# A change to a kernel

A Trainium2 kernel in Tile for eight cores. Each change is traced through the code before it is run; then its result is given, and at the end why.

## The inputs

From the reference program:

~~~python
D_MODEL = 1024
BATCH = 1
SEQ = 2048
DEPTH = 1
ATT_HEADS = 8
ATT_KV_HEADS = 2
HEAD_DIM = 64
ATT_WIDTH = ATT_HEADS * HEAD_DIM
KV_WIDTH = ATT_KV_HEADS * HEAD_DIM
IDX_HEADS = 8
IDX_DIM = 64
TOPK_MAX = 256
Q_BLOCK = 128
ROPE_THETA = 500000.0
ROPE_FRACTION = 4
HG_HEADS = 4
HG_KDIM = 128
HG_VDIM = 128
HG_FWIDTH = HG_HEADS * HG_KDIM
HG_WIDTH = HG_HEADS * HG_VDIM
CHUNK = 64
MIX_WIDTH = ATT_WIDTH + HG_WIDTH
D_FF = ((-(-8 * D_MODEL // 3) + 255) // 256) * 256
NORM_EPS = 1e-6
IN_SPLITS = (ATT_WIDTH, KV_WIDTH, KV_WIDTH, IDX_HEADS * IDX_DIM, IDX_DIM, IDX_HEADS,
             HG_FWIDTH, HG_FWIDTH, HG_WIDTH, HG_WIDTH)
IN_WIDTH = sum(IN_SPLITS)
kernel_name = "hymba_dsa_hgrn2_sandwich_layer"
_drawn_inputs = setup_float32
def setup_float32(seed: int = 0) -> dict:
    key = jax.random.key(0)
    ks = jax.random.split(key, 13)
    f32 = jnp.float32
    def w(k, shape, fan_in):
        return jax.random.normal(k, shape, f32) * (fan_in ** -0.5)
    def gain(k, shape):
        return 1.0 + 0.02 * jax.random.normal(k, shape, f32)
    return {
        "x": jax.random.normal(ks[0], (BATCH, SEQ, D_MODEL), f32),
        "norm_pre_mix": gain(ks[1], (DEPTH, D_MODEL)),
        "w_in": w(ks[2], (DEPTH, D_MODEL, IN_WIDTH), D_MODEL),
        "w_out": w(ks[3], (DEPTH, MIX_WIDTH, D_MODEL), MIX_WIDTH),
        "norm_post_mix": gain(ks[4], (DEPTH, D_MODEL)),
        "hg_lower_bound": jax.random.normal(ks[5], (DEPTH + 1, HG_FWIDTH), f32),
        "hg_out_norm": gain(ks[6], (DEPTH, HG_WIDTH)),
        "norm_pre_ffn": gain(ks[7], (DEPTH, D_MODEL)),
        "w_gate": w(ks[8], (DEPTH, D_MODEL, D_FF), D_MODEL),
        "w_up": w(ks[9], (DEPTH, D_MODEL, D_FF), D_MODEL),
        "w_down": w(ks[10], (DEPTH, D_FF, D_MODEL), D_FF),
        "norm_post_ffn": gain(ks[11], (DEPTH, D_MODEL)),
    }
def setup_float32(seed=0):
    import zlib
    import numpy as np
    out = dict(_drawn_inputs(seed))
    spreads = {}
    factors = {'norm_post_mix': 3.496,
     'hg_out_norm': 3.459,
     'norm_pre_ffn': 3.443,
     'norm_post_ffn': 4.894}
    for name, (base, spread) in spreads.items():
        noise = np.random.default_rng([zlib.crc32(name.encode()), seed]).standard_normal(out[name].shape)
        drawn = base * np.exp(spread * noise) if base else spread * noise
        out[name] = __import__('jax').numpy.asarray(drawn.astype(out[name].dtype))
    for name, factor in factors.items():
        out[name] = (out[name] * factor).astype(out[name].dtype)
    return out
def setup_inputs():
    return {k: jnp.asarray(v).astype(jnp.bfloat16) for k, v in setup_float32(0).items()}
~~~

## The kernel

This version passes the check below.

~~~python
from statistics import NormalDist
import numpy as np
import ml_dtypes
import concourse.bass as bass
from concourse import mybir
FP = mybir.dt.float32
BF = mybir.dt.bfloat16
AF = mybir.ActivationFunctionType
OP = mybir.AluOpType
NB, J, R = 16, 16, 8
D, DFF, NF = 1024, 2816, 22
EPS = 1e-6
NITER = 7
OV = (12.0, 4.0)
NR = 6
CQ, CK, CV, CQI, CKI, CWI, CHQ, CHF, CHI, CHG = 0, 512, 640, 768, 1280, 1344, 1352, 1864, 2376, 2888
def input_shard_spec():
    return {}
def _tables():
    i = np.arange(256)
    b, j = i // 16, i % 16
    half = 8
    inv = 500000.0 ** (-np.arange(half, dtype=np.float32) / half)
    inv = inv.astype(np.float32)
    cs = np.zeros((8, 128, 2, 256), np.float32)
    cs[:, :, 0, :] = 1.0
    small = np.zeros((8, 128, 32), np.float32)
    small[:, :, 16:16 + NITER] = 2.0 ** -(np.arange(NITER) + 1)
    sel = np.zeros((8, 128, 128), np.float32)
    for r in range(8):
        t = (128 * b + 16 * r + j).astype(np.float32)
        ang = (t[None, :] * inv[:, None]).astype(np.float32)
        c, s = np.cos(ang), np.sin(ang)
        for base in (0, 64):
            cs[r, base:base + 8, 0] = c
            cs[r, base + 8:base + 16, 0] = c
            cs[r, base:base + 8, 1] = s
            cs[r, base + 8:base + 16, 1] = -s
        for T in range(2):
            tq = t[T * 128:(T + 1) * 128]
            n = 1024.0 * (T + 1)
            small[r, :, T] = tq
            kp = np.minimum(n - (tq + 1) + 256, n - 1)
            small[r, :, 2 + T] = np.sqrt(kp / (n - kp)) * 1.002 + 1e-3
            small[r, :, 4 + T] = np.sqrt((n - 256) / 256.0) * 1.002 + 1e-3
            nv = tq + 1
            pr = np.clip(1 - 256 / nv, 1e-3, 1 - 1e-3)
            z = np.array([NormalDist().inv_cdf(float(v)) for v in pr])
            kap = np.sqrt(2 * np.pi) * np.exp(z * z / 2) / nv
            small[r, :, 24 + T] = z
            small[r, :, 26 + T] = kap
            for i_, o_ in enumerate(OV):
                small[r, :, 28 + 2 * T + i_] = -kap * (256 + o_)
            small[r, :, 6 + T] = (tq >= 256).astype(np.float32)
            small[r, :, 8 + T] = np.where(tq >= 256, 0.0, -1e29)
        h, sh = r % 4, r // 4
        small[r, :, 10 + h] = 1.0
        for q in range(64):
            sel[r, sh * 64 + q, q] = 1.0
            sel[r, sh * 64 + q, 64 + q] = 1.0
    rot = np.zeros((128, 128), np.float32)
    for base in (0, 64):
        for d in range(8):
            rot[base + d, base + d + 8] = 1.0
            rot[base + d + 8, base + d] = 1.0
    cb = np.zeros((128, 4, 128), np.float32)
    cb[:, 0] = np.eye(128)
    cb[:, 1] = rot
    cb[:, 2] = 1.0
    return cs, small, sel.astype(ml_dtypes.bfloat16), cb.astype(ml_dtypes.bfloat16)
def kernel(tc, ins, outs):
    nc = tc.nc
    V, A, PE, G, SY = nc.vector, nc.scalar, nc.tensor, nc.gpsimd, nc.sync
    groups = [list(range(8))]
    out = outs[0]
    cs_np, small_np, sel_np, cb_np = _tables()
    t_cs = nc.inline_tensor(cs_np, name="tabcs")
    t_small = nc.inline_tensor(small_np, name="tabsmall")
    t_sel = nc.inline_tensor(sel_np, name="tabsel")
    t_cb = nc.inline_tensor(cb_np, name="tabcb")
    cmask_np = np.triu(np.ones((32, 32), np.int32))
    t_cm = nc.inline_tensor(np.tile(cmask_np, (4, 1)).astype(np.int32), name="tabcm")
    rst_np = np.ones((128, 1024), np.float32)
    rst_np[:, ::32] = 0.0
    t_rst = nc.inline_tensor(rst_np.astype(ml_dtypes.bfloat16), name="tabrst")
    pidA = A.partition_id()
    pidS = SY.partition_id()
    x = ins["x"]
    w_in = ins["w_in"][0].rearrange("(k p) e -> p k e", p=128)
    w_out = ins["w_out"][0]
    w_gate = ins["w_gate"][0].rearrange("(k p) e -> p k e", p=128)
    w_up = ins["w_up"][0].rearrange("(k p) e -> p k e", p=128)
    w_down = ins["w_down"][0].rearrange("(f p) e -> p f e", p=128)
    import contextlib
    es = contextlib.ExitStack()
    ps = es.enter_context(tc.tile_pool(name="ps", bufs=1, space=bass.MemoryType.PSUM))
    P0 = es.enter_context(tc.tile_pool(name="p0", bufs=1))
    def b1(shape=(128, 512), dt=FP):
        return ps.tile(list(shape), dt, name="b1", tag="b1", bufs=4)
    def b2(shape=(128, 2, 512), dt=FP):
        return ps.tile(list(shape), dt, name="b2", tag="b2", bufs=2)
    xt = P0.tile([128, 2, D], BF, name="xt")
    xv = x[:, :, :].rearrange("o (b r j) d -> (o r) b j d", r=R, j=J)[bass.ds(pidA, 1)]
    for T in range(2):
        A.dma_start(out=xt[:, T, :],
                    in_=xv[:, T * 8:(T + 1) * 8].rearrange("o b j d -> (o b) j d"))
    cb = P0.tile([128, 4, 128], BF, name="cb")
    SY.dma_start(out=cb[:], in_=t_cb[:, :, :])
    ident, rot, ones = cb[:, 0, :], cb[:, 1, :], cb[:, 2, :]
    def wslice(w, a, b):
        return lambda t: SY.dma_start(out=t[:].rearrange("p (k c) -> p k c", k=8)[:, :, 0:b - a], in_=w[:, :, a:b])
    def ld_kv(t):
        v = t[:].rearrange("p (k c) -> p k c", k=8)
        SY.dma_start(out=v[:, :, 0:256], in_=w_in[:, :, CK:CQI])
        SY.dma_start(out=v[:, :, 256:328], in_=w_in[:, :, CKI:CHQ])
    def ld_wo(a):
        return lambda t: SY.dma_start(out=t[:].rearrange("p (k c) -> p k c", k=4),
                                      in_=w_out[a:a + 512].rearrange("(h p) d -> p h d", p=128))
    def ld_gu(f):
        def go(t):
            v = t[:].rearrange("p (a k c) -> p a k c", a=2, k=8)
            SY.dma_start(out=v[:, 0], in_=w_gate[:, :, f * 128:f * 128 + 256])
            SY.dma_start(out=v[:, 1], in_=w_up[:, :, f * 128:f * 128 + 256])
        return go
    def ld_dn(f):
        m = min(4, NF - f)
        return lambda t: SY.dma_start(out=t[:].rearrange("p (f c) -> p f c", f=4)[:, 0:m, :], in_=w_down[:, f:f + m, :])
    plan = [("kv", ld_kv), ("qi", wslice(w_in, CQI, CKI)), ("hq", wslice(w_in, CHQ, CHF)),
            ("hf", wslice(w_in, CHF, CHI)), ("hi", wslice(w_in, CHI, CHG)), ("q", wslice(w_in, CQ, CK)),
            ("hg", wslice(w_in, CHG, 3400))]
    plan += [("sig", lambda t: None), ("sn", lambda t: None)]
    plan += [("wo0", ld_wo(0)), ("wo1", ld_wo(512))]
    plan += [(f"gu{f}", ld_gu(f)) for f in range(0, NF, 2)]
    plan += [(f"dn{f}", ld_dn(f)) for f in range(0, NF, 4)]
    pidx_of = {nm: i for i, (nm, _) in enumerate(plan)}
    ring = []
    gates = {}
    cap = [2]
    Pr = es.enter_context(tc.tile_pool(name="wr", bufs=1))
    def fetch(upto):
        while len(ring) <= min(upto, len(plan) - 1):
            nm, fn = plan[len(ring)]
            t = Pr.tile([128, 4096], BF, name="wr_" + nm, tag="wr", bufs=NR)
            if nm in gates:
                A.copy(out=t[0:1, 0:1], in_=gates[nm])
            fn(t)
            ring.append(t)
    def W(nm, oldest=None):
        i = pidx_of[nm]
        base = pidx_of[oldest] if oldest else i
        fetch(max(i, min(base + NR - 1, cap[0])))
        return ring[i]
    gpre = P0.tile([128, 2, 8], BF, name="gpre")
    hgn = P0.tile([128, 4], BF, name="hgn")
    hlb = P0.tile([128, 2, 4], BF, name="hlb")
    with nc.allow_non_contiguous_dma("gains by partition"):
        A.dma_start(out=gpre[:, 0, :], in_=ins["norm_pre_mix"][0].rearrange("(k p) -> p k", p=128))
    small = P0.tile([128, 32], FP, name="small")
    SY.dma_start(out=small[:], in_=t_small[bass.ds(pidS, 1)].rearrange("o p k -> (o p) k"))
    fetch(0)
    cs = P0.tile([128, 2, 256], FP, name="cs")
    SY.dma_start(out=cs[:], in_=t_cs[bass.ds(pidS, 1)].rearrange("o p c k -> (o p) c k"))
    fetch(2)
    selm = P0.tile([128, 128], BF, name="selm")
    SY.dma_start(out=selm[:], in_=t_sel[bass.ds(pidS, 1)].rearrange("o p k -> (o p) k"))
    with nc.allow_non_contiguous_dma("gains by partition"):
        SY.dma_start(out=gpre[:, 1, :], in_=ins["norm_pre_ffn"][0].rearrange("(k p) -> p k", p=128))
        SY.dma_start(out=hgn[:], in_=ins["hg_out_norm"][0].rearrange("(h p) -> p h", p=128))
        SY.dma_start(out=hlb[:], in_=ins["hg_lower_bound"].rearrange("l (h p) -> p l h", p=128))
    cm = P0.tile([128, 32], mybir.dt.int32, name="cm")
    SY.dma_start(out=cm[:], in_=t_cm[:, :])
    rst = P0.tile([128, 1024], BF, name="rst")
    SY.dma_start(out=rst[:], in_=t_rst[:, :])
    nhalf = P0.tile([128, 8], FP, name="nhalf")
    G.memset(nhalf[:], -0.5)
    phalf = P0.tile([128, 1], FP, name="phalf")
    G.memset(phalf[:], 0.5)
    def rstd_of(ssq, n, eps, width, nm):
        m = P0.tile([128, width], FP, name=nm + "_m")
        V.tensor_scalar(out=m[:], in0=ssq, scalar1=1.0 / n, scalar2=eps, op0=OP.mult, op1=OP.add)
        rs = P0.tile([128, width], FP, name=nm + "_r")
        G.tensor_tensor(out=rs[:], in0=m[:], in1=nhalf[:, 0:width], op=OP.pow)
        return rs
    gat = P0.tile([128, R, 768], BF, name="gat")
    qT = P0.tile([128, 4, 256], BF, name="qT")
    qiT = P0.tile([128, 4, 256], BF, name="qiT")
    wi = P0.tile([128, 2, 8], FP, name="wi")
    gg = P0.tile([128, 4, 256], BF, name="gg")
    recv = P0.tile([128, R, 768], BF, name="recv")
    ro = [P0.tile([128, R, 128], BF, name=f"ro{T}") for T in range(2)]
    gatI = gat[:, :, 512:768]
    gatK = gat[:, :, 0:512]
    CC = tc.collective(replica_groups=groups, shared_outs=[gat[:], recv[:], ro[0][:], ro[1][:]], sems=5)
    cc = CC.__enter__()
    attT = P0.tile([128, 4, 256], BF, name="attT")
    hgT = P0.tile([128, 4, 256], BF, name="hgT")
    lbs = P0.tile([128, 4], FP, name="lbs")
    Pidx = tc.tile_pool(name="pidx", bufs=1, reuse_waits="tile")
    pidx = Pidx.__enter__()
    S = [pidx.tile([128, 1024 * (T + 1)], FP, name=f"S{T}") for T in range(2)]
    mq = [pidx.tile([128, 1024 * (T + 1)], BF, name=f"mq{T}") for T in range(2)]
    Kt = pidx.tile([128, NB, 128], BF, name="Kt")
    Vt = pidx.tile([128, NB, 128], BF, name="Vt", tag="selT", bufs=1)
    Pl = tc.tile_pool(name="pl", bufs=1, reuse_waits="tile")
    pl = Pl.__enter__()
    h2T = pl.tile([128, 8, 256], BF, name="h2T")
    gB = pl.tile([128, 2, D], BF, name="gB")
    SY.dma_start(out=gB[:, 0, :], in_=ins["norm_post_mix"][0:1, :].partition_broadcast(128).rearrange("p o d -> p (o d)"))
    SY.dma_start(out=gB[:, 1, :], in_=ins["norm_post_ffn"][0:1, :].partition_broadcast(128).rearrange("p o d -> p (o d)"))
    Pin = tc.tile_pool(name="pin", bufs=1, reuse_waits="tile")
    pin = Pin.__enter__()
    def wv(nm, oldest=None):
        return W(nm, oldest)[:].rearrange("p (k c) -> p k c", k=8)
    hT = pin.tile([128, 8, 256], BF, name="hT")
    ssq = P0.tile([128, 8], FP, name="ssq")
    def norm_stat(src, ssq_col, nm):
        junk = pin_junk(nm)
        A.activation(out=junk[:], in_=src, func=AF.Square, accum_out=ssq[:, ssq_col:ssq_col + 1])
        return rstd_of(ssq[:, ssq_col:ssq_col + 1], D, EPS, 1, nm)
    def norm_a(src, rs, nm):
        hh = pin_junk(nm + "h")
        V.tensor_scalar(out=hh[:], in0=src, scalar1=rs[:, 0:1], scalar2=None, op0=OP.mult)
        pt = b1((128, 8, 128), BF)
        for k in range(8):
            PE.transpose(pt[:, k, :], hh[:, k * 128:(k + 1) * 128], ident)
        return pt
    def norm_b(pt, T, gain, dst):
        V.tensor_tensor(out=dst[:, :, T * 128:(T + 1) * 128], in0=pt[:],
                        in1=gain.unsqueeze(2).broadcast_to([128, 8, 128]), op=OP.mult)
    def norm_T(src, T, gain, dst, rs, nm):
        norm_b(norm_a(src, rs, nm), T, gain, dst)
    jpool = [pl]
    def pin_junk(nm):
        return jpool[0].tile([128, D], BF, name="junk", tag="junk", bufs=2)
    tk = S[1]
    G.iota(tk[:], pattern=[[1, 2048]], base=0, channel_multiplier=0, allow_small_or_imprecise_dtypes=True)
    MS = tc.manual_schedule(engines={mybir.EngineType.DVE})
    MS.__enter__()
    rs1 = [norm_stat(xt[:, T, :], T, f"n1{T}") for T in range(2)]
    wkv = wv("kv")
    wki = pin.tile([128, 8, 2, 64], BF, name="wki")
    nrm = [norm_a(xt[:, T, :], rs1[T], f"n1{T}") for T in range(2)]
    for T in range(2):
        norm_b(nrm[T], T, gpre[:, 0, :], hT)
        if T == 0:
            V.tensor_copy(out=wki[:], in_=wkv[:, :, 256:320].unsqueeze(2).broadcast_to([128, 8, 2, 64]))
    for T in range(2):
        V.tensor_scalar(out=mq[T][:], in0=tk[:, 0:1024 * (T + 1)], scalar1=small[:, T:T + 1], scalar2=-1e30,
                        op0=OP.is_gt, op1=OP.mult)
    def lbs_prep():
        dl = P0.tile([128, 4], FP, name="dl")
        V.tensor_tensor(out=dl[:], in0=hlb[:, 0, :], in1=hlb[:, 1, :], op=OP.subtract)
        lbsel = P0.tile([128, 4], FP, name="lbsel")
        V.tensor_tensor(out=lbsel[:], in0=dl[:], in1=small[:, 10:14], op=OP.mult)
        V.reduce_sum(out=lbs[:, 3:4], in_=lbsel[:], axis=mybir.AxisListType.X)
        A.activation(out=lbs[:, 3:4], in_=lbs[:, 3:4], func=AF.Tanh, scale=0.5)
        V.tensor_scalar(out=lbs[:, 0:1], in0=lbs[:, 3:4], scalar1=0.25, scalar2=0.75, op0=OP.mult, op1=OP.add)
        V.tensor_scalar(out=lbs[:, 1:2], in0=lbs[:, 3:4], scalar1=-0.25, scalar2=0.25, op0=OP.mult, op1=OP.add)
    def proj(cols, ptile):
        for k in range(8):
            PE.matmul(ptile, lhsT=cols(k), rhs=hT[:, k, :], start=(k == 0), stop=(k == 7))
    def rope_a(pt):
        t1 = pin.tile([128, 2, 256], BF, name="ropet", tag="ropet", bufs=2)
        V.tensor_tensor(out=t1[:, 0, :], in0=pt, in1=cs[:, 0, :], op=OP.mult)
        V.tensor_tensor(out=t1[:, 1, :], in0=pt, in1=cs[:, 1, :], op=OP.mult)
        return t1
    def rope_p(pt):
        raw = pin.tile([128, 256], FP, name="roper", tag="roper", bufs=2)
        A.copy(out=raw[:], in_=pt)
        t1 = pin.tile([128, 2, 256], BF, name="ropet", tag="ropet", bufs=2)
        G.tensor_tensor(out=t1[:, 0, :], in0=raw[:], in1=cs[:, 0, :], op=OP.mult)
        G.tensor_tensor(out=t1[:, 1, :], in0=raw[:], in1=cs[:, 1, :], op=OP.mult)
        return t1
    def rope_b(t1, dst):
        pr = b1((128, 256))
        PE.matmul(pr[:], lhsT=ident, rhs=t1[:, 0, :], start=True, stop=False)
        PE.matmul(pr[:], lhsT=rot, rhs=t1[:, 1, :], start=False, stop=True)
        A.copy(out=dst, in_=pr[:])
    def rope(pt, dst):
        rope_b(rope_a(pt), dst)
    snd = pin.tile([128, 768], BF, name="snd")
    def gather(k, dst, src):
        n_ = cc.remote_dma_broadcast_einops(dst, src, remote_sem=cc.sems[k], repeat="R p f -> S p R f")
        cc.wait_inc(cc.sems[k], n_, acquire=[dst])
    def alltoall(k, dst, src):
        n_ = cc.remote_dma_broadcast_einops(dst, src, remote_sem=cc.sems[k], rearrange="R p S f -> S p R f")
        cc.wait_inc(cc.sems[k], n_, acquire=[dst])
    pkv = b1((128, 2, 256))
    proj(lambda k: wki[:, k].rearrange("p a c -> p (a c)"), pkv[:, 0, 0:256])
    rope(pkv[:, 0, 0:256], snd[:, 512:768])
    gather(0, gatI, snd[:, 512:768])
    gates["hf"] = snd[0:1, 512:513]
    cap[0] = 100
    lbs_prep()
    wqi = wv("qi", "kv")
    pw = b1((128, 2, 8))
    for T in range(2):
        for k in range(8):
            PE.matmul(pw[:, T, :], lhsT=hT[:, k, T * 128:(T + 1) * 128], rhs=wkv[:, k, 320:328],
                      start=(k == 0), stop=(k == 7))
    V.tensor_copy(out=wi[:], in_=pw[:])
    pend = []
    for hp in range(6):
        if hp < 4:
            pq = b1((128, 2, 256))
            proj(lambda k: wqi[:, k, 128 * hp:128 * (hp + 1)], pq[:, 0, 0:256])
            pend.append(pq)
        if 1 <= hp < 5:
            pend[hp - 1] = rope_a(pend[hp - 1][:, 0, 0:256])
        if hp >= 2:
            rope_b(pend[hp - 2], qiT[:, hp - 2, :])
    dgs = []
    for T in range(2):
        dg = pidx.tile([128, 8, 128], BF, name="dg", tag="dg", bufs=2)
        for h in range(8):
            (G if T else V).tensor_scalar(out=dg[:, h, :], in0=ident, scalar1=wi[:, T, h:h + 1], scalar2=None, op0=OP.mult)
        dgs.append(dg)
    def kv_proj():
        pk = b1((128, 2, 256))
        proj(lambda k: wkv[:, k, 0:128], pk[:, 0, 0:256])
        proj(lambda k: wkv[:, k, 128:256], pk[:, 1, 0:256])
        t1 = rope_p(pk[:, 0, 0:256])
        A.copy(out=snd[:, 256:512], in_=pk[:, 1, 0:256])
        yield
        rope_b(t1, snd[:, 0:256])
        gather(1, gatK, snd[:, 0:512])
    def q_proj():
        wqr = wv("q")
        wq = pin.tile([128, 8, 4, 2, 64], BF, name="wq")
        for a in range(2):
            G.tensor_copy(out=wq[:, :, :, a, :], in_=wqr[:, :, 256 * a:256 * a + 256].rearrange("p k (h c) -> p k h c", h=4))
        pend = []
        for hp in range(6):
            if hp < 4:
                pq = b1((128, 2, 256))
                proj(lambda k: wq[:, k, hp].rearrange("p a c -> p (a c)"), pq[:, 0, 0:256])
                pend.append((hp, pq))
            if 1 <= hp < 5:
                h_, p_ = pend[hp - 1]
                pend[hp - 1] = (h_, rope_p(p_[:, 0, 0:256]))
            if hp >= 2:
                rope_b(pend[hp - 2][1], qT[:, hp - 2, :])
            yield
    def gate_proj():
        whg = wv("hg")
        for h in range(4):
            pq = b1((128, 256))
            proj(lambda k: whg[:, k, 128 * h:128 * (h + 1)], pq[:])
            A.activation(out=gg[:, h, :], in_=pq[:], func=AF.Silu)
            G.tensor_scalar(out=gg[:, h, :], in0=gg[:, h, :], scalar1=hgh[:, h:h + 1], scalar2=None, op0=OP.mult)
            yield
    hgh = P0.tile([128, 4], FP, name="hgh")
    V.tensor_scalar(out=hgh[:], in0=hgn[:], scalar1=1.0, scalar2=None, op0=OP.mult)
    wk = [pidx.tile([128, 8], FP, name=f"wk{T}") for T in range(2)]
    steps = pidx.tile([128, 2, NITER + 1], FP, name="steps")
    mid = [pidx.tile([128, 1], FP, name=f"mid{T}") for T in range(2)]
    tau = [pidx.tile([128, 1], FP, name=f"tau{T}") for T in range(2)]
    bst = [pidx.tile([128, 2 * (T + 1), 6], FP, name=f"bn{T}") for T in range(2)]
    def index_all():
        todo = [(T, c, hp) for T in range(2) for c in range(2 * (T + 1)) for hp in range(4)]
        rls, accs = {}, {}
        for i_ in range(len(todo) + 2):
            if i_ < len(todo):
                T, c, hp = todo[i_]
                pz = b2()
                for s in range(2):
                    PE.matmul(pz[:, s, :], lhsT=qiT[64 * s:64 * s + 64, hp, T * 128:(T + 1) * 128],
                              rhs=gat[64 * s:64 * s + 64, :, 512 + 64 * c:512 + 64 * (c + 1)].rearrange(
                                  "p r (b j) -> p b r j", j=J), start=True, stop=True)
                rl = pidx.tile([128, 2, 512], BF, name="rl", tag="rl", bufs=4)
                if (i_ % 2 == 0) if T == 0 else (i_ % 3 != 1):
                    A.activation(out=rl[:], in_=pz[:], func=AF.Relu)
                else:
                    V.tensor_scalar(out=rl[:], in0=pz[:], scalar1=0.0, scalar2=None, op0=OP.max)
                rls[i_] = rl
            if i_ >= 2:
                T, c, hp = todo[i_ - 2]
                if hp == 0:
                    accs[(T, c)] = b1()
                acc = accs[(T, c)]
                for s in range(2):
                    PE.matmul(acc[:], lhsT=dgs[T][:, 2 * hp + s, :], rhs=rls[i_ - 2][:, s, :],
                              start=(hp == 0 and s == 0), stop=(hp == 3 and s == 1))
                if hp == 3:
                    V.bn_stats(out=bst[T][:, c, :], in_=acc[:])
                    V.tensor_tensor(out=S[T][:, c * 512:(c + 1) * 512], in0=acc[:],
                                    in1=mq[T][:, c * 512:(c + 1) * 512], op=OP.add)
                    if c == 2 * T + 1:
                        index_stats(T)
            yield
    def index_stats(T):
        st = bst[T]
        mv = pidx.tile([128, 2], FP, name=f"mv{T}")
        V.bn_aggr(out=mv[:], in_=st[:].rearrange("p a b -> p (a b)"))
        sd = pidx.tile([128, 4], FP, name=f"sd{T}")
        G.tensor_tensor(out=sd[:, 0:1], in0=mv[:, 1:2], in1=phalf[:], op=OP.pow)
        V.tensor_scalar(out=sd[:, 0:1], in0=sd[:, 0:1], scalar1=1.001, scalar2=1e-20, op0=OP.mult, op1=OP.add)
        V.tensor_scalar(out=sd[:, 1:2], in0=small[:, 2 + T:3 + T], scalar1=sd[:, 0:1], scalar2=None, op0=OP.mult)
        V.tensor_scalar(out=sd[:, 2:3], in0=small[:, 4 + T:5 + T], scalar1=sd[:, 0:1], scalar2=None, op0=OP.mult)
        lo, hi, A_, Ac = (wk[T][:, i:i + 1] for i in (0, 1, 2, 3))
        V.tensor_tensor(out=lo, in0=mv[:, 0:1], in1=sd[:, 1:2], op=OP.subtract)
        V.tensor_tensor(out=hi, in0=mv[:, 0:1], in1=sd[:, 2:3], op=OP.add)
        V.tensor_tensor(out=A_, in0=sd[:, 0:1], in1=small[:, 26 + T:27 + T], op=OP.mult)
        V.tensor_scalar(out=wk[T][:, 3:5], in0=small[:, 28 + 2 * T:30 + 2 * T], scalar1=sd[:, 0:1], scalar2=None, op0=OP.mult)
        V.tensor_scalar(out=mid[T][:], in0=small[:, 24 + T:25 + T], scalar1=sd[:, 0:1], scalar2=mv[:, 0:1], op0=OP.mult, op1=OP.add)
        V.tensor_scalar(out=mid[T][:], in0=mid[T][:], scalar1=lo, scalar2=hi, op0=OP.max, op1=OP.min)
    NA = (1024, 768)
    def topk(T):
        n = 1024 * (T + 1)
        na = NA[T]
        jk = mq[T]
        lo, hi, A_ = (wk[T][:, i:i + 1] for i in (0, 1, 2))
        thr = 255.75 - na / 2.0
        def count():
            cv = ca = None
            if na:
                ca = pidx.tile([128, 1], FP, name=f"ca{T}", tag=f"ca{T}", bufs=2)
                A.activation(out=jk[:, 0:na], in_=S[T][:, 0:na], func=AF.Sign, scale=-1.0, bias=mid[T][:], accum_out=ca[:])
            if na < n:
                cv = pidx.tile([128, 1], FP, name=f"cv{T}", tag=f"cv{T}", bufs=2)
                V.tensor_scalar(out=jk[:, na:n], in0=S[T][:, na:n], scalar1=mid[T][:], scalar2=None, op0=OP.is_ge,
                                op1=OP.add, accum_out=cv[:])
            return ca, cv
        def total(c):
            ca, cv = c
            if cv is None:
                return ca
            V.scalar_tensor_tensor(out=cv[:], in0=ca[:], scalar=-0.5, in1=cv[:], op0=OP.mult, op1=OP.add)
            return cv
        if na == n:
            thr, up, dn, cf = -2.0 * thr, OP.is_le, OP.is_gt, -0.5
        else:
            up, dn, cf = OP.is_ge, OP.is_lt, 1.0
        def small_tile(nm, dt=FP):
            return pidx.tile([128, 1], dt, name=f"{nm}{T}", tag=f"{nm}{T}", bufs=2)
        for k in range(len(OV) + 1):
            c = count()
            yield
            c = total(c)
            g, ng = small_tile("gi", mybir.dt.int32), small_tile("ng", mybir.dt.int32)
            V.tensor_scalar(out=g[:], in0=c[:], scalar1=thr, scalar2=None, op0=up)
            V.tensor_scalar(out=ng[:], in0=c[:], scalar1=thr, scalar2=None, op0=dn)
            V.copy_predicated(out=lo, mask=g[:], data=mid[T][:])
            V.copy_predicated(out=hi, mask=ng[:], data=mid[T][:])
            if k == len(OV):
                break
            t1, mc = small_tile("t1"), small_tile("mc")
            V.scalar_tensor_tensor(out=t1[:], in0=g[:], scalar=2 * OV[k] / cf, in1=c[:], op0=OP.mult, op1=OP.add)
            V.tensor_scalar(out=t1[:], in0=t1[:], scalar1=na / 2.0 / cf, scalar2=A_, op0=OP.add, op1=OP.mult)
            V.tensor_tensor(out=mc[:], in0=mid[T][:], in1=wk[T][:, 3 + k:4 + k], op=OP.add)
            V.scalar_tensor_tensor(out=mid[T][:], in0=t1[:], scalar=cf, in1=mc[:], op0=OP.mult, op1=OP.add)
            V.tensor_scalar(out=mid[T][:], in0=mid[T][:], scalar1=lo, scalar2=hi, op0=OP.max, op1=OP.min)
        w = small_tile("w")
        V.tensor_tensor(out=w[:], in0=hi, in1=lo, op=OP.subtract)
        V.tensor_scalar(out=steps[:, T, 0:NITER], in0=small[:, 16:16 + NITER], scalar1=w[:], scalar2=None, op0=OP.mult)
        V.tensor_tensor(out=mid[T][:], in0=lo, in1=steps[:, T, 0:1], op=OP.add)
        for k in range(NITER):
            c = count()
            yield
            c = total(c)
            g = small_tile("g")
            V.tensor_scalar(out=g[:], in0=c[:], scalar1=thr, scalar2=steps[:, T, k:k + 1], op0=up, op1=OP.mult)
            nxt = steps[:, T, min(k + 1, NITER - 1):min(k + 1, NITER - 1) + 1]
            V.tensor_scalar(out=mid[T][:], in0=g[:], scalar1=mid[T][:], scalar2=nxt, op0=OP.add, op1=OP.subtract)
        V.tensor_scalar(out=tau[T][:], in0=mid[T][:], scalar1=small[:, 6 + T:7 + T], scalar2=small[:, 8 + T:9 + T],
                        op0=OP.mult, op1=OP.add)
    def rec_proj():
        sa = pin.tile([128, 2, 4, 768], BF, name="sa")
        whq, whf, whi = wv("hq", "hq"), wv("hf", "hq"), wv("hi", "hq")
        for h in range(4):
            hc = slice(128 * h, 128 * (h + 1))
            if h % 2 == 0:
                pq = b1((128, 2, 256))
                for a in range(2):
                    proj(lambda k: whq[:, k, 128 * (h + a):128 * (h + a + 1)], pq[:, a, :])
                A.activation(out=sa[:, 0, h:h + 2, 0:256], in_=pq[:], func=AF.Silu)
                yield
            pq = b1((128, 2, 256))
            proj(lambda k: whf[:, k, hc], pq[:, 0, :])
            proj(lambda k: whi[:, k, hc], pq[:, 1, :])
            A.copy(out=sa[:, 0, h, 256:768].rearrange("p (a b) -> p a b", a=2), in_=pq[:])
            G.tensor_copy(out=sa[:, 1, h, :], in_=sa[:, 0, h, :])
            yield
        alltoall(2, recv[:], sa[:].rearrange("p s h f -> p (s h) f"))
    def tview(off, hf):
        return recv[:, :, off + hf * 128:off + hf * 128 + 128].rearrange("p r (b j) -> p b r j", j=J)
    def o4(ap):
        return ap.rearrange("p (b r j) -> p b r j", r=R, j=J)
    sig, sn = [], []
    def hgrn_prep():
        sg, sb = W("sig", "hg")[:].bitcast(FP), W("sn", "hg")[:].bitcast(FP)
        for hf in range(2):
            a, b_ = sg[:, hf * 1024:(hf + 1) * 1024], sb[:, hf * 1024:(hf + 1) * 1024]
            A.activation(out=o4(a), in_=tview(256, hf), func=AF.Tanh, scale=0.5)
            sn.append(a)
            sig.append(b_)
        yield
        A.activation(out=lbs[:, 2:3], in_=lbs[:, 1:2], func=AF.Ln, scale=2.0)
        for hf in range(2):
            A.activation(out=sig[hf], in_=sn[hf], func=AF.Ln, scale=lbs[:, 1:2], bias=lbs[:, 0:1])
        yield
    def weave(a, *others):
        for _ in a:
            for o in others:
                next(o, None)
    def drain(*gs):
        for g in gs:
            for _ in g:
                pass
    def step(g, n=1):
        for _ in range(n):
            next(g, None)
    rp, qp, gp, ia, t0, t1 = rec_proj(), q_proj(), gate_proj(), index_all(), topk(0), topk(1)
    kvp = kv_proj()
    hp_ = hgrn_prep()
    for k, _ in enumerate(ia):
        if k >= 11 and k % 3 == 2:
            step(t0)
    Vb = pidx.tile([128, NB, 2, 65], BF, name="Vb")
    G.memset(Vb[:, :, :, 64:65], 1.0)
    def vb_make():
        for dst, off in ((Vt, 256), (Kt, 0)):
            G.tensor_copy(out=dst[:].rearrange("p b (r j) -> p b r j", j=J),
                          in_=gat[:, :, off:off + 256].rearrange("p r (b j) -> p b r j", j=J))
        for q in range(2):
            pt = b1((128, 8, 128), BF)
            for b in range(8):
                PE.transpose(pt[:, b, :], Vt[:, q * 8 + b, :], ident)
            V.tensor_copy(out=Vb[:, q * 8:(q + 1) * 8, :, 0:64], in_=pt[:].rearrange("p b (g d) -> p b g d", g=2))
            yield
    vb = vb_make()
    rounds = [[rp, rp], [rp, rp], [rp, rp, rp], [kvp, kvp, qp], [qp, qp, qp, gp], [qp, qp, gp, hp_], [gp, gp, vb, vb, hp_]]
    for r in rounds:
        step(t1)
        step(t0)
        for g in r:
            step(g)
    drain(kvp, qp, rp, gp, vb, t0)
    Pin.__exit__(None, None, None)
    fetch(pidx_of["hg"] + NR)
    Ph = tc.tile_pool(name="ph", bufs=1, reuse_waits="tile")
    ph = Ph.__enter__()
    vblks = [ph.tile([128, 8, 4, 64], BF, name=f"vblk{i}") for i in range(2)]
    ablks = [ph.tile([128, 8, 128], BF, name=f"ablk{i}") for i in range(2)]
    for i in range(2):
        G.memset(vblks[i][:], 0.0)
        G.memset(ablks[i][:], 0.0)
    hvt = ph.tile([128, 8, 128], BF, name="hvt")
    hx = {}
    R0 = ph.tile([128, 64], FP, name="R0")
    G.memset(R0[:], 0.0)
    tl_ = ph.tile([128, 65], FP, name="tl_")
    G.memset(tl_[:, 0:1], 0.0)
    decs = ph.tile([128, 65], FP, name="decs")
    dz = ph.tile([128, 4, 16], FP, name="dz")
    G.memset(dz[:], 0.0)
    G.memset(decs[:, 64:65], 0.0)
    def hpre(hf):
        vblk, ablk = vblks[hf], ablks[hf]
        vdup = ph.tile([128, 8, 128], BF, name="vdup", tag="vdup", bufs=2)
        G.tensor_copy(out=hvt[:].rearrange("p b (r j) -> p b r j", j=J), in_=tview(512, hf))
        for q in range(2):
            pv = b1((128, 4, 128), FP)
            for g in range(4):
                PE.matmul(pv[:, g, :], lhsT=hvt[:, q * 4 + g, :], rhs=selm[:], start=True, stop=True)
            A.copy(out=vdup[:, q * 4:q * 4 + 4, :], in_=pv[:])
        yield
        for j in range(4):
            G.tensor_copy(out=vblk[32 * j:32 * j + 32, :, j, :], in_=vdup[32 * j:32 * j + 32, :, 0:64])
        yield
        bb = ph.tile([128, 32, 32], FP, name="bb")
        V.tensor_tensor_scan(out=bb[:].rearrange("p a b -> p (a b)"), data0=rst[:], data1=sig[hf], initial=0.0,
                             op0=OP.mult, op1=OP.add)
        yield
        bm = ph.tile([128, 32], FP, name="bm", tag="bm", bufs=2)
        V.tensor_copy(out=bm[:], in_=bb[:, :, 15])
        dd = bb
        V.tensor_tensor(out=dd[:], in0=bb[:], in1=bm[:].unsqueeze(2).broadcast_to([128, 32, 32]), op=OP.subtract)
        V.tensor_scalar(out=dd[:], in0=dd[:], scalar1=-80.0, scalar2=80.0, op0=OP.max, op1=OP.min)
        V.tensor_copy(out=tl_[:, hf * 32 + 1:hf * 32 + 33], in_=dd[:, :, 31])
        db = ph.tile([128, 32], FP, name="db", tag="db", bufs=2)
        V.tensor_tensor(out=db[:], in0=bm[:], in1=tl_[:, hf * 32:hf * 32 + 32], op=OP.add)
        A.activation(out=decs[:, hf * 32:hf * 32 + 32], in_=db[:], func=AF.Exp)
        for q in range(2):
            c0 = hf * 32 + q * 16
            V.tensor_copy(out=dz[:, hf * 2 + q, 0:15], in_=decs[:, c0 + 1:c0 + 16])
        yield
        e1 = ph.tile([128, 1024], BF, name="e1", tag="e1", bufs=2)
        e2 = ph.tile([128, 1024], BF, name="e2", tag="e2", bufs=2)
        df = dd[:].rearrange("p a b -> p (a b)")
        A.activation(out=e1[:], in_=df, func=AF.Exp)
        A.activation(out=e2[:], in_=df, func=AF.Exp, scale=-1.0, bias=lbs[:, 2:3])
        qt, kt = e1, e2
        V.tensor_tensor(out=o4(qt[:]), in0=tview(0, hf), in1=o4(e1[:]), op=OP.mult)
        V.scalar_tensor_tensor(out=kt[:], in0=sn[hf], scalar=1.0, in1=e2[:], op0=OP.subtract, op1=OP.mult)
        yield
        pkn = b1((128, 8, 128), BF)
        for g in range(8):
            PE.transpose(pkn[:, g, :], kt[:, g * 128:(g + 1) * 128], ident)
        kn = ph.tile([128, 8, 128], BF, name="kn", tag="kn", bufs=2)
        A.copy(out=kn[:], in_=pkn[:])
        for q in range(2):
            pa = b1((128, 4, 128), FP)
            for g in range(4):
                gs = slice((q * 4 + g) * 128, (q * 4 + g + 1) * 128)
                PE.matmul(pa[:, g, :], lhsT=kt[:, gs], rhs=qt[:, gs], start=True, stop=True)
            for j in range(4):
                sl = slice(32 * j, 32 * j + 32)
                V.copy_predicated(out=ablk[sl, q * 4:q * 4 + 4, sl], mask=cm[sl, :].unsqueeze(1).broadcast_to([32, 4, 32]),
                                  data=pa[sl, :, sl])
            yield
        hx[hf] = (qt, kn, vdup, vblk, ablk)
    def hstate(hf):
        qt, kn, vdup, vblk, ablk = hx[hf]
        po = b1((128, 4, 128), FP)
        so = ph.tile([128, R, 128], BF, name="so", tag="so", bufs=2)
        for q in range(2):
            gi = hf * 2 + q
            dec = ph.tile([128, 32, 16], FP, name="dec", tag="dec", bufs=1)
            G.tensor_copy(out=dec[:], in_=dz[:, gi, :].unsqueeze(1).broadcast_to([128, 32, 16]))
            Rb = ph.tile([128, 64], BF, name="Rb", tag="Rb", bufs=2)
            if gi > 0:
                V.tensor_scalar(out=R0[:], in0=R0[:], scalar1=decs[:, gi * 16:gi * 16 + 1], scalar2=None, op0=OP.mult)
                V.tensor_copy(out=Rb[:], in_=R0[:])
            Sb = ph.tile([128, 64, 16], BF, name="Sb", tag="Sb", bufs=2)
            for vh in range(2):
                vs = slice(vh * 32, vh * 32 + 32)
                pu = b1((128, 32, 16), FP)
                for g in range(4):
                    PE.matmul(pu[:, :, g * 4:(g + 1) * 4].rearrange("p v c -> p c v"),
                              lhsT=kn[:, q * 4 + g, :], rhs=vblk[:, q * 4 + g, :, vs],
                              start=True, stop=True, skip_group_check=True)
                if gi > 0:
                    V.tensor_tensor(out=pu[:, :, 0], in0=pu[:, :, 0], in1=R0[:, vs], op=OP.add)
                V.tensor_tensor_scan(out=Sb[:, vs, :].rearrange("p v c -> p (v c)"), data0=pu[:].rearrange("p v c -> p (v c)"),
                                     data1=dec[:].rearrange("p v c -> p (v c)"), initial=0.0, op0=OP.add, op1=OP.mult)
                if gi < 3:
                    V.tensor_tensor(out=R0[:, vs], in0=pu[:, :, 15], in1=Sb[:, vs, 14], op=OP.add)
                yield
            first = True
            pq_ = slice(64 * q, 64 * q + 64)
            for c in range(16):
                if gi == 0 and c == 0:
                    continue
                PE.matmul(po[pq_, c // 4, (c % 4) * 32:(c % 4) * 32 + 32],
                          lhsT=Rb[:] if c == 0 else Sb[:, :, c - 1],
                          rhs=qt[:, (q * 16 + c) * 32:(q * 16 + c + 1) * 32], start=first, stop=False,
                          skip_group_check=True)
                first = False
            for g in range(4):
                PE.matmul(po[pq_, g, :], lhsT=vdup[:, q * 4 + g, 0:64], rhs=ablk[:, q * 4 + g, :],
                          start=False, stop=(g == 3), skip_group_check=True)
            for s in range(2):
                A.mul(out=so[64 * s:64 * s + 64, :, 64 * q:64 * q + 64].rearrange("p r (b j) -> p b r j", j=J),
                      in_=po[pq_].rearrange("p b (r j) -> p b r j", j=J), mul=-0.5)
        alltoall(3 + hf, ro[hf][:], so[:])
    def finish(T):
        def oh(s):
            return ro[T][64 * s:64 * s + 64, 4 * s:4 * s + 4, :]
        sq = pidx.tile([128, 4, 128], BF, name="sq")
        for s in range(2):
            A.activation(out=sq[64 * s:64 * s + 64], in_=oh(s), func=AF.Square)
        pss = b1((128, 4))
        for h in range(4):
            PE.matmul(pss[:, h:h + 1], lhsT=sq[:, h, :], rhs=cb[:, 2, 0:1], start=True, stop=True)
        rso = rstd_of(pss[:], 128, EPS, 4, f"rso{T}")
        dgo = pidx.tile([128, 4, 128], BF, name="dgo")
        for h in range(4):
            V.tensor_scalar(out=dgo[:, h, :], in0=ident, scalar1=rso[:, h:h + 1], scalar2=None, op0=OP.mult)
        pbc = b1((128, 4, 128))
        PE.matmul(pbc[:], lhsT=ones, rhs=dgo[:], start=True, stop=True)
        tl = slice(T * 128, (T + 1) * 128)
        V.tensor_tensor(out=gg[:, :, tl], in0=pbc[:], in1=gg[:, :, tl], op=OP.mult)
        for s in range(2):
            pr_ = slice(64 * s, 64 * s + 64)
            V.tensor_tensor(out=hgT[pr_, :, tl], in0=gg[pr_, :, tl], in1=oh(s), op=OP.mult)
    def attention(T):
        n = 128 * (T + 1)
        nb = 8 * (T + 1)
        selT = pidx.tile([128, 16, 128], BF, name="selT", tag="selT", bufs=1)
        mneg = mq[T]
        V.tensor_scalar(out=mneg[:], in0=S[T][:], scalar1=tau[T][:], scalar2=-1e9, op0=OP.is_lt, op1=OP.mult)
        for q in range(nb // 8):
            pt = b1((128, 8, 128), BF)
            for b in range(8):
                PE.transpose(pt[:, b, :], mneg[:, 128 * (q * 8 + b):128 * (q * 8 + b) + 128], ident)
            V.tensor_copy(out=selT[:, q * 8:(q + 1) * 8, :], in_=pt[:])
        yield
        rc = pidx.tile([128, 2, 4], FP, name="rc")
        att = pidx.tile([128, 8, 64], BF, name="att")
        jobs = [(g, b) for g in range(2) for b in range(0, nb, 2)]
        prev = None
        pOs = {}
        for k in range(len(jobs) + 1):
            if k < len(jobs):
                g, b = jobs[k]
                lo = 64 if b - 8 * T >= 4 else 0
                m = 128 - lo
                pS = b2()
                for i_ in range(2):
                    PE.matmul(pS[:, i_, 0:4 * m].rearrange("p (h q) -> p h q", h=4),
                              lhsT=Kt[64 * g:64 * g + 64, b + i_, :],
                              rhs=qT[64 * g:64 * g + 64, :, T * 128 + lo:T * 128 + 128], start=True, stop=False)
                    PE.matmul(pS[:, i_, 0:4 * m].rearrange("p (h q) -> p h q", h=4), lhsT=ident,
                              rhs=selT[:, b + i_, lo:128].unsqueeze(1).broadcast_to([128, 4, m]), start=False, stop=True)
                Pt = pidx.tile([128, 2, 512], BF, name="Pt", tag="rl", bufs=4)
                A.activation(out=Pt[:, :, 0:4 * m], in_=pS[:, :, 0:4 * m], func=AF.Exp, scale=0.125)
            if prev is not None:
                pg_, pb, pP, plo, pm_ = prev
                if pb == 0:
                    pOs[pg_] = b1((128, 4, 65))
                pO = pOs[pg_]
                for i_ in range(2):
                    for h in range(4):
                        PE.matmul(pO[plo:128, h, :], lhsT=pP[:, i_, h * pm_:h * pm_ + pm_], rhs=Vb[:, pb + i_, pg_, :],
                                  start=(pb + i_ == 0 and h == 0), stop=(pb + i_ == nb - 1 and h == 3),
                                  skip_group_check=True)
                if pb == nb - 2:
                    V.reciprocal(out=rc[:, pg_, :], in_=pO[:, :, 64])
                    V.tensor_tensor(out=att[:, pg_ * 4:pg_ * 4 + 4, :], in0=pO[:, :, 0:64],
                                    in1=rc[:, pg_, :].unsqueeze(2).broadcast_to([128, 4, 64]), op=OP.mult)
            if k < len(jobs):
                prev = (g, b, Pt, lo, m)
                yield
        pt = b1((128, 4, 128), BF)
        for k in range(4):
            PE.transpose(pt[:, k, :], att[:, 2 * k:2 * k + 2, :].rearrange("p a d -> p (a d)"), ident)
        A.copy(out=attT[:, :, T * 128:(T + 1) * 128], in_=pt[:])
    def post_norm(pm, T, gidx, dst, col, eps, nm):
        junk = pin_junk(nm)
        A.activation(out=junk[:], in_=pm, func=AF.Square, accum_out=ssq[:, col:col + 1])
        rs = rstd_of(ssq[:, col:col + 1], D, eps, 1, nm)
        tmp = pl.tile([128, D], FP, name="pntmp", tag="pntmp", bufs=1)
        V.scalar_tensor_tensor(out=tmp[:], in0=pm, scalar=rs[:, 0:1], in1=gB[:, gidx, :], op0=OP.mult, op1=OP.mult)
        V.tensor_tensor(out=dst if dst is not None else tmp[:], in0=tmp[:], in1=xt[:, T, :], op=OP.add)
        return tmp
    def outproj(T):
        wo = [W(f"wo{a}", "wo0")[:].rearrange("p (k c) -> p k c", k=4) for a in range(2)]
        pm = b2((128, 1024))
        for c in range(2):
            for k in range(8):
                src = attT[:, k, :] if k < 4 else hgT[:, k - 4, :]
                PE.matmul(pm[:, c * 512:(c + 1) * 512], lhsT=src[:, T * 128:(T + 1) * 128],
                          rhs=wo[k // 4][:, k % 4, c * 512:(c + 1) * 512], start=(k == 0), stop=(k == 7))
        x1 = post_norm(pm[:], T, 0, None, 2 + T, EPS, f"pm{T}")
        norm_T(x1[:], T, gpre[:, 1, :], h2T, norm_stat(x1[:], 4 + T, f"n2{T}"), f"n2{T}")
        G.tensor_copy(out=xt[:, T, :], in_=x1[:])
    actA = gat[:].rearrange("p r f -> p (r f)")[:, 0:2 * NF * 128].rearrange("p (t f n) -> p t f n", t=2, f=NF)
    def ffn_up():
        for f in range(NF):
            gu = W(f"gu{f - f % 2}")[:].rearrange("p (a k c) -> p a k c", a=2, k=8)
            fc = slice((f % 2) * 128, (f % 2) * 128 + 128)
            pg = b1((128, 2, 256))
            for a in range(2):
                for k in range(8):
                    PE.matmul(pg[:, a, 0:256], lhsT=gu[:, a, k, fc], rhs=h2T[:, k, :], start=(k == 0), stop=(k == 7))
            th = pl.tile([128, 256], FP, name="th", tag="th", bufs=2)
            A.activation(out=th[:], in_=pg[:, 0, 0:256], func=AF.Silu)
            V.tensor_tensor(out=actA[:, :, f, :], in0=th[:].rearrange("p (t n) -> p t n", t=2),
                            in1=pg[:, 1, 0:256].rearrange("p (t n) -> p t n", t=2), op=OP.mult)
    ov = out[:, :, :].rearrange("o (b r j) d -> (o r) b j d", r=R, j=J)
    def ffn_down(T):
        pm = b2((128, 1024))
        for f in range(NF):
            wd = W(f"dn{f - f % 4}", "dn0")[:].rearrange("p (f c) -> p f c", f=4)
            for c in range(2):
                PE.matmul(pm[:, c * 512:(c + 1) * 512], lhsT=actA[:, T, f, :],
                          rhs=wd[:, f % 4, c * 512:(c + 1) * 512], start=(f == 0), stop=(f == NF - 1))
        post_norm(pm[:], T, 1, xt[:, T, :], 6 + T, EPS, f"pf{T}")
    def output(T):
        for c in range(2):
            ev = land[T][c]
            cl = slice(c * 512, (c + 1) * 512)
            with tc.collective(replica_groups=groups, shared_outs=[ev], sems=1, stream=f"out{c}") as co:
                (rs_,) = co.sems
                n_ = co.remote_dma_broadcast_einops(ev, xt[:, T, cl], remote_sem=rs_, repeat="R p f -> S p R f")
                co.wait_inc(rs_, n_, acquire=[ev])
            for r in range(R):
                (SY if r % 2 else A).dma_start(out=ov[r, T * 8:(T + 1) * 8, :, cl], in_=ev[:, r, :])
    def chain(*gs):
        for g in gs:
            yield from g
    a0, a1 = attention(0), attention(1)
    p0, p1, hs0, hs1 = hpre(0), hpre(1), hstate(0), hstate(1)
    drain(hp_)
    for k, _ in enumerate(t1):
        step(p0, 2)
        step(a0, 2)
        step(p1)
    drain(p0)
    step(a1)
    step(p1)
    drain(a0)
    step(a1)
    step(p1)
    for _ in hs0:
        step(a1)
        step(p1)
    drain(p1)
    n1 = 0
    for _ in hs1:
        step(a1)
        n1 += 1
        if n1 == 3:
            finish(0)
    CC.__exit__(None, None, None)
    Ph.__exit__(None, None, None)
    step(a1)
    outproj(0)
    drain(a1)
    finish(1)
    outproj(1)
    MS.__exit__(None, None, None)
    es2 = contextlib.ExitStack()
    Po = es2.enter_context(tc.tile_pool(name="po", bufs=1, reuse_waits="tile"))
    land = [[Po.tile([128, R, 512], BF, name=f"land{T}{c}")[:] for c in range(2)] for T in range(2)]
    ffn_up()
    for T in range(2):
        ffn_down(T)
        output(T)
    es2.close()
    Pl.__exit__(None, None, None)
    Pidx.__exit__(None, None, None)
    es.close()
~~~

## The check

Each version is built for the chip and then run in the instruction-level simulator with its race detector on. The run must end, and the outputs must be finite and agree with the reference within bounds. A version can fail by a data race, a semaphore race, a deadlock, NaN or inf, wrong values, a read of memory that it has not written, or a refusal by the build. The simulator fills memory that was never written with NaN and refuses most reads of bytes that still belong to an earlier tile. Tile gives a tile its slot at its first write; tiles of one tag take their slots in the order in which the code first writes them, while other ready work may be reordered; a deadlock over slots is found when the kernel is built.

## Change 1, to the kernel above

~~~diff
--- before.py
+++ after.py
@@ -234,7 +234,7 @@
         return jpool[0].tile([128, D], BF, name="junk", tag="junk", bufs=2)
     tk = S[1]
     G.iota(tk[:], pattern=[[1, 2048]], base=0, channel_multiplier=0, allow_small_or_imprecise_dtypes=True)
-    MS = tc.manual_schedule(engines={mybir.EngineType.DVE})
+    MS = tc.manual_schedule(engines={mybir.EngineType.DVE, mybir.EngineType.Pool, mybir.EngineType.Activation})
     MS.__enter__()
     rs1 = [norm_stat(xt[:, T, :], T, f"n1{T}") for T in range(2)]
     wkv = wv("kv")
~~~

### Trace

1. The diff has one hunk. `tc.manual_schedule(engines={DVE})` becomes `{DVE, Pool, Activation}`, opened before `rs1` and closed by `MS.__exit__` after `outproj(1)`. No buffer, bank, semaphore, tag, shape or index is altered. It touches only the issue order of ScalarE and GpSimd, which now keep the traced order as VectorE already did. TensorE and the SY queue stay free.

2. No operand, space or arithmetic changes, so legality and values follow the old lines. The Trainium skill's PSUM page states that the ScalarE, VectorE and GpSimdE queues are strict FIFO, so an instruction that waits at the head holds everything behind it. Question: does any ScalarE or GpSimd instruction wait on something traced after it? Data dependencies point backwards in the trace. Slot reuse need not: a tile may be first written before the last reader of its predecessor is traced.

3. Weight ring, `NR = 6`. The gate copy `A.copy(out=t[0:1, 0:1], in_=gates[nm])` for `hf` is traced in `wv("qi", "kv")`, after rope wrote `snd[:, 512:768]`, and uses a fresh fourth slot. `sig` and `sn` are first written in `hgrn_prep`. First-write order is kv, qi, hq, hf, hi, q, hg, wo0, wo1, gu0, sig, sn, so the first six must be done by `sn`. `rec_proj` reads hi in rounds 0 to 2, `kv_proj` reads kv in round 3, and `q_proj` copies q at its start in round 3; `hp_` starts in round 5. This closes.

4. Tag `selT`, `bufs=1`, holds `Vt`, then attention(0)'s mask, then attention(1)'s. `vb_make` reads `Vt` before the loop. For the other two the positions are needed. `t1` yields 3 + 7 = 10 times; seven rounds take 7, so `for k, _ in enumerate(t1)` has 3 bodies, each with `step(p0, 2)`, `step(a0, 2)`, `step(p1)`.

5. attention(0): nb = 8, so 8 jobs and 9 yields. Six steps give the mask yield and jobs 0 to 4. Jobs 5, 6 and 7 remain, and each has a TensorE matmul reading `rhs=selT[:, b + i_, lo:128]`. They are traced only in `drain(a0)`.

6. Before that drain, `step(a1)` traces `V.tensor_copy(out=selT[:, q * 8:(q + 1) * 8, :], in_=pt[:])` for T = 1. Its slot is attention(0)'s, so VectorE stops there until jobs 5, 6 and 7 have read the old mask. In the earlier order this resolves, because the ScalarE exponentials of attention(0) could go ahead without it.

7. The next line is `step(p1)`. p1 has taken three steps: vdup, vblk and the scan into `bb`. Its fourth segment starts with `V.tensor_copy(out=bm[:], in_=bb[:, :, 15])`, goes on to `V.tensor_tensor(out=db[:], ...)`, then `A.activation(out=decs[:, hf * 32:hf * 32 + 32], in_=db[:], func=AF.Exp)`. The VectorE lines stand behind the stopped mask copy, so `db` cannot be written and this Exp waits. It is now ahead of every ScalarE instruction of `drain(a0)`.

8. Can jobs 5 to 7 finish without those ScalarE instructions? Each takes `pS = b2()`, tag `b2` with `bufs=2`. The Exps of jobs 3 and 4 are traced before `step(a1)`, so jobs 5 and 6 get both slots. Job 7 needs one back, released by job 5's `A.activation(out=Pt[:, :, 0:4 * m], ...)`. That Exp lies behind the `decs` Exp.

9. The cycle is: VectorE mask copy for T = 1 → job 7's matmul reading the old mask → `b2` slot → job 5's Exp → (ScalarE order) `decs` Exp → `db` → (VectorE order) mask copy. Question: can TensorE reordering break it? It cannot supply a third `b2` slot, and job 7's read of `selT` is required for the release. The cycle stands on every schedule.

10. GpSimd: p1's `vblk` copies write `vblks[1]` and `R0`, `dz` come from earlier memsets; the `dec` copy reads `dz` before its traced scan. No line there joins the cycle.

11. Nothing found races or yields wrong numbers ahead of it: holding more order changes only the issue order. The circular wait over slots is certain, and should be met when the kernel is built, so the forecast is a deadlock.

Verdict before the run: it deadlocks (chance of passing: 4 in 100).

### Result

The version deadlocked.

~~~text
concourse.bass_interp.DeadlockException: Deadlock detected!
Tile dec_1467 (needed by I-1468, InstTensorCopy from kernel.py::620) is waiting for a slot of tag 'dec' (without tag= or offset=, a tile's tag is its name) of pool 'ph' (bufs=1); all of that tag's slots are held by dec_1368.
Tile b2_1320 (needed by I-1321, InstMatmult from kernel.py::701) is waiting for a slot of tag 'b2' (without tag= or offset=, a tile's tag is its name) of pool 'ps' (bufs=2); all of that tag's slots are held by b2_1289, b2_1305.
Tile wr_gu6_1737 (needed by I-1738, InstDMACopy from kernel.py::122) is waiting for a slot of tag 'wr' of pool 'wr' (bufs=6); all of that tag's slots are held by wr_gu0_928, wr_gu2_1036, wr_gu4_1734, wr_sig_638, wr_wo0_849, wr_wo1_851.
Tile selT_1257 (needed by I-1268, InstTensorCopy from kernel.py::687) is waiting for a slot of tag 'selT' (without tag= or offset=, a tile's tag is its name) of pool 'pidx' (bufs=1); all of that tag's slots are held by selT_1085.
Tile b1_1372 (needed by I-1373, InstMatmult from kernel.py::630) is waiting for a slot of tag 'b1' (without tag= or offset=, a tile's tag is its name) of pool 'ps' (bufs=4); all of that tag's slots are held by b1_1259, b1_1269, b1_1296, b1_1345.
If the tiles on a line above must be live at the same time, raise bufs= for their tag or give some of them another tag.
Core 0, ins I-1278, InstTensorCopy from kernel.py::687 deadlocked waiting for instruction I-1268, InstTensorCopy from kernel.py::687 to start in instruction I-1278
Core 0, ins I-1280, InstTensorCopy from kernel.py::576 deadlocked waiting for instruction I-1278, InstTensorCopy from kernel.py::687 to start in instruction I-1280
Core 0, ins I-1281, InstTensorTensor from kernel.py::578 deadlocked waiting for instruction I-1280, InstTensorCopy from kernel.py::576 to complete in instruction I-1281
[cut]
~~~

## Trying a fix

Step 9 found this cycle: `selT_1257` waits on `selT_1085`, I-1268 holds VectorE's I-1278, I-1280 and I-1281, and `b2_1320` waits on `b2_1289` and `b2_1305`. The message is cut. The repair traces attention(0)'s last readers before the new mask.

~~~diff
--- before.py
+++ after.py
@@ -789,7 +789,7 @@
         step(p1)
     drain(p0)
+    drain(a0)
     step(a1)
     step(p1)
-    drain(a0)
     step(a1)
     step(p1)
~~~

With `drain(a0)` first, every reader of the old mask and every Exp of attention(0) precedes the T = 1 mask copy and p1's `decs` Exp. Recounting the other tags finds backward releases: `b1` stays within 4, `b2` within 2, `dec` and `bb` within 1, and the ring fills exactly 6 at `sn`, after `hi` and `q` are done. The remaining risk is a hidden wait in the collectives under the fixed Pool order. Chance of passing: 88 in 100.

The patched version passed the check.

The run confirms that with `drain(a0)` moved ahead of `step(a1)` the check passes while all three engines stay in the set; the patched version was not run on a chip. It cures the fault. It gives up an interleaving: the tail of attention(0) is now traced before the T = 1 mask and p1's fourth segment. The forecast's slot counts were read from the code; the pass agrees with them but measures none.

## Why change 1 failed

Bounded slots plus a kept order may not form a circle: on held engines, a reused slot's new first write may not stand ahead of work that the old tile's last readers need. The rule comes from the code and the deadlock message. The printed lines show the `selT` and `b2` waits and the VectorE chain; that job 5's Exp waits behind the `decs` Exp on ScalarE is read from the code, since the message is cut. With only VectorE held these lines were safe, since job 5's Exp could go ahead of the `decs` Exp.

On a chip. The build stops while the instructions are being ordered, so no program exists and nothing reaches a chip.

The trace in hindsight. The forecast was right, by the real cause. Step 9 decided it, on steps 5 to 8. The recount agrees: `t1` yields 3 + 7 = 10 with 7 taken in the rounds, six steps of attention(0) reach job 4, and two `b2` slots serve jobs 5 and 6. The patched version changes only where `drain(a0)` stands, and it passes.

Step 10 is partly false: "`R0`, `dz` come from earlier memsets". `dz[:, hf * 2 + q, 0:15]` is also written on VectorE from `decs`, and `hstate` rewrites `R0` on VectorE, though no GpSimd line reads `R0`. GpSimd is not part of the minimal circle, although a GpSimd copy into `dec` is reported waiting.

Step 1 took it as given that the listed engines keep traced order. The result agrees with that.

To carry over. When `manual_schedule` is widened to another engine, take each reused slot and check whether its new first write is traced before the old tile's last readers (here `selT`), then follow every held engine's traced order from that write to whatever those readers wait for (here a `b2` slot).
